# A change to a kernel

A Trainium2 kernel in raw Bass. Each change is traced through the code before it is run; then its result is given, and at the end why.

## The inputs

From the reference program:

~~~python
D_MODEL = 2048
BATCH = 1
SEQ = 256
DEPTH = 2
N_A_LAYERS = DEPTH // 2
N_B_LAYERS = DEPTH - N_A_LAYERS
SSM_WIDTH = D_MODEL // 2
SSM_GROUP = 16
SSM_GROUPS = SSM_WIDTH // SSM_GROUP
SSM_STATE = 64
DT_MIN = 0.001
DT_MAX = 0.1
N_HEADS = 16
HEAD_DIM = 128
N_KV_HEADS = 4
HEADS_PER_KV = N_HEADS // N_KV_HEADS
ATTN_WIDTH = N_HEADS * HEAD_DIM
KV_WIDTH = N_KV_HEADS * HEAD_DIM
N_BRANCH = 3
CMP_BLOCK = 32
CMP_STRIDE = 16
SEL_BLOCK = 64
N_SELECT = 16
WINDOW = 512
Q_BLOCK = 64
B_IN_WIDTH = ATTN_WIDTH * (1 + N_BRANCH) + N_BRANCH * N_HEADS
LN_EPS = 1e-5
DEEPNORM_ALPHA = (2 * DEPTH) ** 0.25
DEEPNORM_BETA = (8 * DEPTH) ** -0.25
MASK_VALUE = -1e30
FORCE_SCORE = 1e6
DEPTH_2 = 1
EPS = 1e-6
CHUNK = 64
A_HEADS = 8
A_DK = 128
A_DV = 128
A_WIDTH = A_HEADS * A_DV
B_QK_HEADS = 4
B_V_HEADS = 8
B_DK = 128
B_DV = 128
B_WIDTH = B_V_HEADS * B_DV
CONV = 4
B_CONV_CH = 2 * B_QK_HEADS * B_DK + B_WIDTH
MIX_WIDTH = A_WIDTH + B_WIDTH
P_HEADS = 8
N_KEYS = 128
P_DKEY = 256
def setup_inputs(seed=0):
    out = dict(first_inputs(seed))
    for name, value in second_inputs(seed + 1).items():
        if name != "x":
            out[name + "_2"] = value
    return out
def setup_inputs(seed=0):
    import zlib
    import numpy as np
    out = dict(_drawn_inputs(seed))
    spreads = {}
    factors = {'a_lam_re': 64.0,
     'a_lam_im': 29.016,
     'a_log_dt': 31.488,
     'a_b_re': 34.808,
     'a_b_im': 36.864,
     'a_c_re': 34.184,
     'a_c_im': 34.304,
     'a_b_glu': 61.037,
     'cmp_pos_k': 64.0,
     'cmp_pos_v': 8.0,
     'hgrn_norm_g_2': 57.886,
     'gdn_norm_g_2': 58.392,
     'final_norm_g_2': 24.596,
     'ffn_norm_g_2': 19.873}
    for name, (base, spread) in spreads.items():
        noise = np.random.default_rng([zlib.crc32(name.encode()), seed]).standard_normal(out[name].shape)
        drawn = base * np.exp(spread * noise) if base else spread * noise
        out[name] = jnp.asarray(drawn.astype(out[name].dtype))
    for name, factor in factors.items():
        out[name] = (out[name] * factor).astype(out[name].dtype)
    return out
~~~

## The kernel

This version passes the check below. Parts that the changes do not touch are left out, as marked.

~~~python
import itertools
from collections import namedtuple
from contextlib import ExitStack
import numpy as np
import concourse.bass as bass
from concourse import mybir
F32 = mybir.dt.float32
F32R = mybir.dt.float32r
BF16 = mybir.dt.bfloat16
U32 = mybir.dt.uint32
ALU = mybir.AluOpType
ACT = mybir.ActivationFunctionType
AX = mybir.AxisListType
P = 128
T = 256
TT = T // P
D = 2048
KC = D // P
PIECES = 4
PIECE = 1024
RAW = 3
SLOTS = 6
BANKS = 3
BANK = 512
# ... lines 25 to 29 left out
NCMP, CSTRIDE, CBLOCK = (T - 32) // 16 + 1, 16, 32
# ... lines 31 to 40 left out
N_A_IN, N_GLU, N_A_OUT, N_KV, N_B_IN, N_B_OUT, N_IN2, N_OUT2, N_WQ = 8, 2, 4, 12, 32, 8, 28, 8, 8
AT_A_IN = 0
AT_GLU = AT_A_IN + N_A_IN
# ... lines 44 to 54 left out
SEGMENTS = (((AT_B_IN + 8, "weights", 0),)
            + tuple((AT_B_IN + 9 + n, "weights", 8 * (n % 3) + n // 3 - n) for n in range(24))
            + ((AT_IN2, "weights", 0),)
# ... lines 58 to 63 stand in the diff
LOW0 = RING0 + RAW * PIECE
WORK0 = LOW0 + SLOTS * PIECE // 2
X_HIGH = SLOTS * PIECE
SMALL_HIGH = X_HIGH + KC * T
ROUNDED = SMALL_HIGH + 1024
KINDS = [[(i, half, kk) for i in order for half in range(2) for kk in range(KC // PIECES)]
# ... lines 70 to 72 left out
def channel_products(w, x, ws, xs):
    (wh, wl), (xh, xl) = w, x
    return ((wh[:, ws], xh[:, xs]), (wl[:, ws], tops(xh, xs.start, xs.stop)),
            (tops(wh, ws.start, ws.stop), xl[:, xs]))
def token_products(w, x, ws, xs):
# ... lines 78 to 87 stand in the diff
    def __init__(self, eng, own):
        self.eng, self.own, self.n = eng, own, {}
    def __call__(self, ins, sem=None):
        sem = self.own if sem is None else sem
# ... lines 92 to 95 left out
class Kernel:
    def __init__(self, nc, ctx, ins, out):
        self.nc, self.ctx, self.ins, self.out, self.part = nc, ctx, ins, out, []
        self.mem = ctx.enter_context(nc.sbuf_tensor("mem", [P, MEM], F32))
        self.rounded = ctx.enter_context(nc.sbuf_tensor("rounded", [P, ROUNDED], F32R))
        self.ps = ctx.enter_context(nc.psum_tensor("ps", [P, 8, BANK], F32))
        self.landed = [self.sem(f"piece_landed_{s}") for s in range(RAW)]
        self.high_done = self.sem("high_done")
        self.low_done = self.sem("low_done")
        self.multiplied = self.sem("multiplied")
        self.bank_free = self.sem("bank_free")
        self.cleared = self.sem("semaphores_cleared")
        (self.rows_done, self.rows_drained, self.first_in, self.normed, self.turned, self.flattened, self.x_high,
         self.x_low) = (self.sem("next_" + n) for n in
                        "rows_done rows_drained first_pieces normed turned flattened x_high x_low".split())
        self.kept = []
        self.issued = 0
# ... lines 113 to 116 left out
        self.spare = self.at(2 * P - WORK0, 8)
        self.part = []
    def sem(self, name):
        handle = self.nc.alloc_semaphore(name)
        self.part.append(handle)
        return handle
    def owned(self):
        own, self.part = self.part, []
# ... lines 125 to 129 left out
    def clear(self, pool, sems, past):
        pool.wait_ge(self.multiplied, past)
        for s in sems:
            pool.sem_clear(s)
        self.nc.gpsimd.memset(self.spare[:, 7:8], 0.0).then_inc(self.cleared, 1)
    def at(self, off, n):
        assert WORK0 + off + n <= MEM, (off, n)
        return self.mem[:, WORK0 + off:WORK0 + off + n]
    def split_x(self, low, at=0, n=KC * T):
        return self.rounded[:, X_HIGH + at:X_HIGH + at + n], self.at(low, n // 2).bitcast(BF16)
    def split_small(self, low, n, at=0):
        return self.rounded[:, SMALL_HIGH + at:SMALL_HIGH + at + n], self.at(low, n // 2).bitcast(BF16)
    def raw(self, s):
        return self.mem[:, RING0 + s * PIECE:RING0 + (s + 1) * PIECE]
    def parts(self, s):
        low = LOW0 + s * PIECE // 2
        return self.rounded[:, s * PIECE:(s + 1) * PIECE], self.mem[:, low:low + PIECE // 2].bitcast(BF16)
# ... lines 147 to 152 left out
    def stream(self, sp, upto, ahead=RAW):
        upto = min(PIECES * upto + ahead, PIECES * AT_EXPERTS + RAW)
        while self.issued < upto:
            i = self.issued
# ... lines 157 to 159 left out
            src = self.ins[name]
            groups = (end - i) // RAW
            if i >= RAW and groups >= 2:
                with sp.Fori(0, groups) as g:
                    for j in range(RAW):
                        sp.wait_ge(self.low_done, g * RAW + (i + j - RAW + 1))
                        sp.dma_start(self.raw(ring(i + j) % RAW),
                                     src[bass.ds(g * RAW + (i + j + shift), 1)].rearrange("a p n -> (a p) n")
                                     ).then_inc(self.landed[ring(i + j) % RAW], 16)
                self.issued += groups * RAW
            else:
                if i >= RAW:
                    sp.wait_ge(self.low_done, i - RAW + 1)
                sp.dma_start(self.raw(ring(i) % RAW), src[i + shift]).then_inc(self.landed[ring(i) % RAW], 16)
                self.issued += 1
# ... lines 175 to 181 stand in the diff
        r = ring(c)
        wh, wl = self.parts(r % SLOTS)
        dve.wait_ge(self.high_done, m * per + (c + 1))
        self.nc.vector.tensor_tensor(wl, self.raw(r % RAW), wh.bitcast(F32),
                                     ALU.subtract).then_inc(self.low_done, with_skipped(c))
# ... lines 187 to 196 left out
    def piece_products(self, c, part, bank, act, kind):
        products = channel_products if kind == "channel" else token_products
        for n, (i, half, kk) in enumerate(KINDS[part % 2]):
            kc = part * (KC // PIECES) + kk
            if kind == "channel":
                ws = slice(kk * 256 + half * P, kk * 256 + half * P + P)
# ... lines 203 to 211 left out
    def piece(self, pe, c, act, kind):
        t, part = divmod(c, PIECES)
        if part == 0:
            pe.wait_ge(self.bank_free, t + 1)
        pe.wait_ge(self.low_done, c + 1)
        self.piece_products(c, part, t % BANKS, act, kind).then_inc(self.multiplied, 1)
    def multiply(self, pe, first, n, act, kind, ready=None):
        def body(t, j, g):
            bank = (first + j) % BANKS
            pe.wait_ge(self.bank_free, g * BANKS + (first + j + 1))
            for part in range(PIECES):
                c = PIECES * (first + j) + part
                if ready is not None:
                    pe.wait_ge(ready, part + 1)
                pe.wait_ge(self.low_done, g * PIECES * BANKS + (c + 1))
                self.piece_products(c, part, bank, act, kind).then_inc(self.multiplied, 1)
        self.tiles(pe, n, body)
    def row_products(self, c, part, bank, act, tt):
        order = [(i, kk) for i, half, kk in KINDS[part % 2] if half == tt]
        for n, (i, kk) in enumerate(order):
            kc = part * (KC // PIECES) + kk
# ... lines 233 to 237 left out
    def split_and_drain(self, eng, first, n, split, emit=None):
        def pieces(c, g):
            for part in range(PIECES):
                split(eng, PIECES * (first + c) + part, g, PIECES * BANKS)
        def drain(t, j, g):
            if emit:
                eng.wait_ge(self.multiplied, g * PIECES * BANKS + PIECES * (first + j + 1))
# ... lines 245 to 278 left out
class FirstTile:
    def __init__(self, k, index, x, flat, pieces, banks):
        self.k, self.index, self.tile = k, index, FIRST_TILES[index]
        self.x, self.flat, self.pieces, self.banks = x, flat, pieces, banks
    def fetch(self, sp):
        k = self.k
        name, shift = next((name, PIECES * shift) for end, name, shift in SEGMENTS if self.tile < end)
        for part in range(PIECES):
            sp.dma_start(self.pieces[:, part * PIECE:(part + 1) * PIECE],
                         k.ins[name][k.issued + shift]).then_inc(k.first_in, 16)
# ... lines 289 to 299 left out
    def products(self, pe, tt, part):
# ... lines 301 to 305 left out
        for kk, half in itertools.product(range(KC // PIECES), range(2)):
            w_at, x_at = part * PIECE + kk * 256 + half * P, (part * (KC // PIECES) + kk) * T + tt * P
            to = half * 256 + tt * P
            mm = k.nc.tensor.matmul(k.ps[:, self.tile % BANKS, to:to + P], self.pieces[:, w_at:w_at + P],
                                    self.flat[:, x_at:x_at + P], start=(tt == 0 and part == 0 and kk == 0 and half == 0),
                                    stop=(tt == 1 and part == PIECES - 1 and kk == KC // PIECES - 1 and half == 1),
                                    skip_group_check=True)
# ... lines 313 to 319 left out
    def high(self, act, part):
        k, cols = self.k, slice(part * 1024, part * 1024 + 1024)
        act.wait_ge(k.flattened, 8 * self.index + 4 + part + 1)
        k.nc.scalar.copy(self.x[0][:, cols], self.flat[:, cols]).then_inc(k.x_high, 1)
    def low(self, dve, part):
        k, cols = self.k, slice(part * 1024, part * 1024 + 1024)
        dve.wait_ge(k.x_high, PIECES * self.index + part + 1)
        k.nc.vector.tensor_tensor(self.x[1][:, cols], self.flat[:, cols], self.x[0][:, cols].bitcast(F32),
                                  ALU.subtract).then_inc(k.x_low, 1)
    def x_ready(self, pe, part):
        pe.wait_ge(self.k.x_low, PIECES * self.index + part + 1)
class Residual:
# ... lines 332 to 336 left out
    def pieces(self, j):
        at = PIECES * (self.first + j)
# ... lines 339 to 341 left out
    def fetch(self, sp, upto):
        for i, (to, name, layer) in enumerate(self.loads):
            self.k.stream(sp, self.first + 2 + 2 * i, ahead=0)
            src = self.k.ins[name]
            sp.dma_start(to, src if layer is None else src[layer]).then_inc(self.rows_in, 16)
        self.k.stream(sp, upto, ahead=0)
# ... lines 348 to 350 left out
    def multiply(self, pe):
        k, t = self.k, self.first + self.n - 1
        k.multiply(pe, self.first + 1, self.n - 2, self.act, "token")
        for tt in range(TT):
            pe.wait_ge(k.bank_free, t + 1 + 2 * tt)
            for part in range(PIECES):
                c = PIECES * t + part
                if tt == 0:
                    pe.wait_ge(k.low_done, c + 1)
                mm = k.row_products(c, part, self.row_bank(tt), self.act, tt)
                if tt:
                    mm.then_inc(k.multiplied, 1)
            if tt == 0:
                mm.then_inc(k.rows_done, 1)
    def row_bank(self, tt):
        return (self.first + self.n - 1 + 2 * tt) % BANKS
    def last_rows(self, dve, v, tt):
        k, n = self.k, self.n
        t = self.first + n - 1
        at = tt * D + (n - 1) * 256
        if tt == 0:
            dve.wait_ge(k.rows_done, self.index)
        else:
            dve.wait_ge(k.multiplied, PIECES * (t + 1))
# ... lines 375 to 387 left out
        at = tt * D + j * 256
# ... lines 389 to 405 left out
    def high(self, act):
        k, n = self.k, self.n
        a = k.stepper(act, k.astep)
        def squares(j):
            act.wait_ge(k.bank_free, self.drained(j))
            for tt in range(TT):
                self.square(a, tt, j)
        for j in range(n):
            for c in self.pieces(j):
                k.high(act, c)
            if self.scale == 1.0 and j >= 2:
                squares(j - 2)
        if self.scale == 1.0:
            squares(n - 2)
        k.nc.scalar.activation(k.spare[:, 4:6], k.spare[:, 0:2], ACT.Sqrt)
    def low(self, dve):
        k, n = self.k, self.n
        v = k.stepper(dve, k.vstep)
        def rows(a, j):
            return a.rearrange("p (a n) -> p a n", a=TT)[:, :, j * 256:(j + 1) * 256]
        for j in range(n):
            for c in self.pieces(j):
                k.low(dve, c)
            if j:
                t = self.first + j - 1
                dve.wait_ge(k.multiplied, PIECES * (t + 1))
                k.nc.vector.scalar_tensor_tensor(
                    out=rows(self.dst, j - 1), in0=rows(self.x, j - 1), scalar=self.scale,
                    in1=k.ps[:, t % BANKS, :].rearrange("p (a n) -> p a n", a=TT), op0=ALU.mult,
                    op1=ALU.add).then_inc(k.bank_free, 1)
                if self.scale != 1.0:
                    dve.wait_ge(k.bank_free, self.drained(j - 1))
                    for tt in range(TT):
                        at = 6 * n * tt + 6 * (j - 1)
                        own = tt * D + (j - 1) * 256
                        v(k.nc.vector.bn_stats(self.stats[:, at:at + 6], self.dst[:, own:own + 256]))
MAGIC = float(3 << 22)
TWO_PI = (6.28125, 0.00193500518798828125, 3.0199159819e-07)
STEP = 4
NG = T // STEP
S5_TMP, S5_M0, S5_UZ, S5_COS, S5_SIN, S5_PAR = 0, 2048, 4096, 8192, 10240, 12288
# ... lines 447 to 450 left out
def s5_mixer(k):
    nc, ps, ins = k.nc, k.ps, k.ins
    uz = k.at(S5_UZ, 4096)
    x_raw = k.at(S5_BT, 4096)
# ... lines 455 to 462 left out
    b2 = k.at(S5_B2, 2048)
    magz = b2
    bt = [k.at(S5_BT + 2048 * l, 2048) for l in range(STEP)]
    ct = [k.at(S5_CT + 2048 * d, 2048) for d in range(STEP + 1)]
    cos3, sin3 = (k.at(o, 2048).rearrange("p (i t) -> p i t", t=NG) for o in (S5_COS, S5_SIN))
# ... lines 468 to 475 left out
    gel_parts, yy_parts = k.split_x(S5_GLOW, 0, 2048), k.split_x(S5_YLOW, 2048, 2048)
    rows, dst = k.at(8192, 4096), k.at(12288, 4096)
    xs, z_done, g_high, g_low, sig_done, y_done, y_high, y_low = (k.sem(n) for n in (
        "x_rows z_silu g_high g_low sigmoids y_gated y_high y_low").split())
    rows_in, stats = k.sem("ln_rows"), k.at(LN_ST, 48)
    G0, A0, N_GA = PIECES * AT_GLU, PIECES * AT_A_OUT, PIECES * (N_GLU + N_A_OUT)
# ... lines 482 to 488 stand in the diff
        return a[64 * f:64 * f + 64, 1024 * part:1024 * part + 1024].rearrange("p (i c) -> p i c", c=32)[
            :, :, 16 * f:16 * f + 16]
    def dense_of(a, part, f):
        return a[64 * f:64 * f + 64, 512 * part:512 * part + 512].rearrange("p (i c) -> p i c", c=16)
    SPREADS = (bb, b2, b2, b2, ct[1], ct[2], ct[3], ct[4])
    powers, turned, b_copied, c_powers = (k.sem(n) for n in "b_powers b_turned b_copied c_powers".split())
# ... lines 495 to 499 left out
    s_sum, s_read, m_sum, decay, decay_wide, m_copied, m_ready, h_ready, y_sum, gelu_done = (k.sem("s5_" + n) for n in (
        "group_sums sums_read kernels_sum decay decay_wide kernels_copied kernels_ready states_ready y_sum gelu").split())
    S_BANK, Y_BANK = (4, 0), (4, 6)
    y_at = lambda j: ps[:, Y_BANK[j // 4] + (j % 4) // 2, (j % 2) * T:(j % 2) * T + T]
    def high(act, n):
        act.wait_ge(x_in[n], 16)
        nc.scalar.copy(xh[:, n * 1024:(n + 1) * 1024], x_raw[:, n * 1024:(n + 1) * 1024]).then_inc(x_high, 1)
    def sync(sp):
# ... lines 508 to 516 stand in the diff
        k.stream(sp, AT_KV, ahead=0)
    def scalar(act):
# ... lines 519 to 541 stand in the diff
                    ins = nc.scalar.copy(dense_of(out, part, f), own(src, part, f))
            ins.then_inc(sem, 1)
        def expand(n):
# ... lines 545 to 547 left out
            if n in (2, 3):
                act.wait_ge(turned, 4 * n)
            for part in range(2):
# ... lines 551 to 558 stand in the diff
                act.wait_ge(turned, 4 * l + n + 1)
                nc.scalar.copy(bt[l][:, n * BANK:(n + 1) * BANK], ps[:, 4 + n, :]).then_inc(b_copied, 1)
        def beside(t):
            if t == 2:
                expand(0)
            if t >= 4:
                turned_out(t - 4)
            if t >= 5:
# ... lines 567 to 573 stand in the diff
            act.wait_ge(k.multiplied, PIECES * (t + 1))
            dst, src = uz[:, t * BANK:(t + 1) * BANK], ps[:, t % BANKS, :]
            if t < N_A_IN // 2:
                dst = dst.rearrange("p (b l n) -> p b l n", b=2, l=STEP)
                src = src.rearrange("p (b n l) -> p b l n", b=2, l=STEP)
            nc.scalar.copy(dst, src).then_inc(k.bank_free, 1)
            if t == 1:
                make_dense(c_dense, ct[0], c_in_dense)
            if t == 2:
                expand(1)
        zero = k.spare[:, 0:1]
# ... lines 585 to 595 left out
        for h in range(2):
            for s in range(4):
                rows = slice(32 * s, 32 * s + 32)
                dst = mats[h].rearrange("p (n c) -> p n c", c=P)[rows, :, 32 * s:32 * s + 32]
                src = ps[rows, 2 + h, :].rearrange("p (n c) -> p n c", c=32)
                nc.scalar.copy(dst, src).then_inc(m_copied, 1)
        act.wait_ge(skip_in, 16)
# ... lines 603 to 612 left out
        for h in range(2):
            act.wait_ge(y_sum, 2 * h + 2)
            for n in range(2):
                j = 4 * h + 2 * n
                dst = gel[:, j * T:(j + 2) * T].rearrange("p (b n l) -> p b l n", b=2, l=STEP)
                src = ps[:, Y_BANK[h] + n, :].rearrange("p (b l n) -> p b l n", b=2, l=STEP)
                nc.scalar.activation(dst, src, ACT.Gelu_apprx_tanh).then_inc(gelu_done, 1)
# ... lines 620 to 623 left out
        for n in range(N_GLU):
            more(4 if n == 0 else 2)
            t = AT_GLU + n
            act.wait_ge(k.multiplied, PIECES * (t + 1))
# ... lines 628 to 634 left out
            nc.scalar.copy(half(yy_parts[0], n), half(yy, n)).then_inc(y_high, 1)
# ... lines 636 to 638 left out
    def tensor(pe):
        def turn(l):
            src = (bb, b2)[min(l, 1)]
            if l == 0:
                pe.wait_ge(consts, 16)
# ... lines 644 to 682 left out
        def outputs(h, sp):
# ... lines 684 to 686 left out
            for jj in range(4):
                j = 4 * h + jj
                for l in range(STEP):
                    for c in range(2):
                        for s in (2 * sp, 2 * sp + 1):
                            i = 4 * j + s
                            at = c * BANK + ((s % 2) * 4 + jj) * NG
                            mm = nc.tensor.matmul(y_at(j)[32 * s:32 * s + 32, l * NG:(l + 1) * NG],
                                                  ct[l + 1][:, c * 1024 + i * 32:c * 1024 + i * 32 + 32],
                                                  hs[u][:, at:at + NG], start=False,
                                                  stop=(j % 2 == 1 and l == STEP - 1 and c == 1),
                                                  skip_group_check=True)
            mm.then_inc(y_sum, 1)
        def gated_pieces(first, n, parts, low, glu):
            for t in range(first, first + n):
                pe.wait_ge(k.bank_free, t + 1)
                for part in range(PIECES):
                    piece = PIECES * t + part
                    pe.wait_ge(k.low_done, piece + 1)
                    pe.wait_ge(low, 1 + part // 2)
                    for i, kk, sub in itertools.product(range(3), range(ECH // PIECES), range(4 if glu else 2)):
# ... lines 708 to 725 stand in the diff
        pe.wait_ge(b_copied, 4 * STEP)
        sums(0)
        pe.wait_ge(k.bank_free, AT_A_IN + 6 + BANKS)
        kernels()
        pe.wait_ge(k.bank_free, AT_A_IN + N_A_IN + BANKS)
# ... lines 731 to 739 left out
        gated_pieces(AT_A_OUT, N_A_OUT - 1, yy_parts, y_low, False)
        t = AT_A_OUT + N_A_OUT - 1
        pe.wait_ge(k.bank_free, t + 1)
        for sub in range(TT):
            for part in range(PIECES):
                piece = PIECES * t + part
                if sub == 0:
# ... lines 747 to 753 stand in the diff
                if sub:
                    mm.then_inc(k.multiplied, 1)
            if sub == 0:
                mm.then_inc(k.rows_done, 1)
    def gpsimd(pool):
        for a in (bb, ct[1], ct[2], ct[3], ct[4]):
            nc.gpsimd.memset(a, 0.0).then_inc(cleared, 1)
    def vector(dve):
        v = k.stepper(dve, k.vstep)
# ... lines 763 to 770 stand in the diff
        def x_low_of(n):
# ... lines 772 to 779 stand in the diff
        v(ts_(q["n"], q["x"], 1.0 / (2 * np.pi), MAGIC, ALU.mult, ALU.add))
        v(ts_(q["n"], q["n"], -MAGIC, None, ALU.add))
        v(stt(out=q["r"], in0=q["n"], scalar=-TWO_PI[0], in1=q["x"], op0=ALU.mult, op1=ALU.add))
        for part in TWO_PI[1:]:
            v(stt(out=q["r"], in0=q["n"], scalar=-part, in1=q["r"], op0=ALU.mult, op1=ALU.add))
        v(ts_(q["r"], q["r"], 3.1415925, -3.1415925, ALU.min, ALU.max))
        v(ts_(q["half"], q["r"], 0.5, None, ALU.mult), angle)
        v(tt(q["inv"], q["lr"], q["lr"], ALU.mult))
# ... lines 788 to 796 stand in the diff
        v(tt(q["ar"], q["mag"], q["c"], ALU.mult))
        v(tt(q["ai"], q["mag"], q["s"], ALU.mult))
# ... lines 799 to 812 left out
        def turn_by(n, src, re, im, conjugate=False, lows=0):
# ... lines 814 to 816 left out
            (o_r, o_i), (s_r, s_i) = ((r3(a[:, 0:512]), r3(a[:, 512:])) for a in (out, src))
# ... lines 818 to 917 left out
        for h, part in itertools.product(range(2), range(2)):
# ... lines 919 to 972 left out
ATT_SRC, GATE_LOW, ATT_OUT, OUTS = ATT + 1024, ATT + 4992, ATT + 3776, 7
# ... lines 974 to 983 left out
        mm = k.nc.tensor.matmul(out[:, tt * width:tt * width + n], x[:, c * T + tt * P:c * T + tt * P + P],
                                w[:, c * n:(c + 1) * n], start=(c == 0), stop=(c == KC - 1))
    return mm
FLAT1, FIRST1, FLAT2, FIRST2, FLAT3, FIRST3 = 6144, 33152, 4096, 14336, 28160, 14336
def attention(k, before):
    nc, ps = k.nc, k.ps
    hT = k.split_x(H1_LOW)
# ... lines 991 to 1001 left out
    src = [k.at(ATT_SRC + CBLOCK * n_cmp * i, CBLOCK * n_cmp) for i in range(2)]
# ... lines 1003 to 1017 left out
     o_read, z_ready, y_ready, full, split) = (k.sem("att_" + n) for n in (
         "masks cmp_scores cmp_raised cmp_exp cmp_norm scores_ready max_ready probs_ready turned cmp_turned "
         "turned_copied cmp_copied out_ready out_read z_ready y_ready y_turned y_high").split())
# ... lines 1021 to 1032 left out
        at = (tile + g // 2) * BANK + kb * 256 + (g % 2) * HD
        return kv[:, at:at + HD]
    low = k.sem("att_y_low")
# ... lines 1036 to 1051 left out
        at = [PIECES]
# ... lines 1053 to 1107 left out
        for part in range(PIECES - 1):
# ... lines 1109 to 1114 left out
        for part in range(PIECES):
# ... lines 1116 to 1180 left out
        at = [PIECES]
# ... lines 1182 to 1206 left out
        def copy(i):
            tt, h = STEPS[i]
            act.wait_ge(turned, i + 1)
            if i >= 2:
                act.wait_ge(o_ready, i - 1)
            n = 2 * (tt + 1) * P
            nc.scalar.copy(probT[i % 2][:, 0:n], ps[:, 5, 0:n]).then_inc(pt_ready, 1)
# ... lines 1214 to 1237 left out
        for part in range(PIECES):
# ... lines 1239 to 1289 left out
        at = [PIECES]
# ... lines 1291 to 1332 left out
        def copy(i):
            tt, h = STEPS[i]
            s = st[i % 2]
            if i >= 2:
                dve.wait_ge(o_read, i - 1)
            dve.wait_ge(e_ready, i + 1)
            v(nc.vector.reciprocal(s[:, 6:8], s[:, 4:6]))
            v(tt_(s[:, 8:10], s[:, 6:8], gate[:, tt * 48 + 16 + h:tt * 48 + 48:16], ALU.mult))
            dve.wait_ge(c_turned, i + 1)
            v(nc.vector.tensor_copy(cT[i % 2][0:NCMP, :], ps[0:NCMP, 6 + i % 2, 384:512]), ct_ready)
# ... lines 1343 to 1362 left out
        for part in range(PIECES):
# ... lines 1364 to 1418 left out
PRB, QKV, TOK = 14336, 18432, 22528
CM, UM, TM, QM = 14336, 6144, 18432, 20480
NM, AM, QKT = 26624, 28672, 30720
MASKS, GDN_SMALL, BA, W_BETA, BETA_LOW = 32768, 34176, 34752, 34784, 35040
HG_LG, HG_TRI, GAINS, NORM_ST, HG_FAC, SQ = 35168, 35232, 35264, 35520, 35680, 35744
XN_LOW = 36896
# ... lines 1425 to 1434 left out
def second_mixers(k, before):
    nc, ps = k.nc, k.ps
    xT = k.split_x(XN_LOW)
# ... lines 1438 to 1446 left out
    src, qkv, tok, cw = k.at(PRB, 4096), k.at(QKV, 4096), k.at(TOK, 4096), k.at(GDN_SMALL, 64)
# ... lines 1448 to 1460 left out
    half = lambda a, f: a[:, f * 1024:(f + 1) * 1024]
# ... lines 1462 to 1494 left out
    squared, mean, root, gated, full, split = (k.sem("gn_" + n) for n in
# ... lines 1496 to 1500 left out
    low = k.sem("mix_low")
# ... lines 1502 to 1516 left out
    def tensor(pe):
        at = [PIECES]
# ... lines 1519 to 1552 left out
        for part in range(PIECES):
# ... lines 1554 to 1558 left out
        for part in range(PIECES):
# ... lines 1560 to 1701 left out
        def turn_mix(i):
# ... lines 1703 to 1707 left out
            for c in range(2):
                for tt in range(TT):
                    kc = 2 * b + c
# ... lines 1711 to 1728 left out
        at = [PIECES]
# ... lines 1730 to 1779 left out
        for part in range(PIECES):
# ... lines 1781 to 1913 left out
        part = k.at(W_BETA, T)
# ... lines 1915 to 1925 left out
    def vector(dve):
        v = k.stepper(dve, k.vstep)
        tt_, ts_, stt = nc.vector.tensor_tensor, nc.vector.tensor_scalar, nc.vector.scalar_tensor_tensor
        at = [PIECES]
# ... lines 1930 to 1979 left out
        for part in range(PIECES):
# ... lines 1981 to 2172 left out
        def gate(i, tt, at=0, n=1024):
# ... lines 2174 to 2216 left out
        def mix_low(i):
            b = MIX_TURN[i]
            dve.wait_ge(split, i + 1)
            tt_(ml[:, b * BANK:(b + 1) * BANK], ps[:, MIX_BANKS[i], :],
                mh[:, b * BANK:(b + 1) * BANK].bitcast(F32), ALU.subtract).then_inc(low, 1)
# ... lines 2222 to 2234 left out
WG, HN_LOW, YACC = 0, 32768, H3
# ... lines 2236 to 2255 left out
def peer(k, before):
    nc, ps = k.nc, k.ps
    hT = k.split_x(HN_LOW)
    h3, hn, f_st = k.at(H3, 4096), k.at(0, 4096), k.at(FFN_ST, 64)
    k.h3_rows = nc.dram_tensor("h3_rows", (P, TT * D), F32, kind="Internal").ap()
    k.spilled, f_mean, f_root = (k.sem("fn_" + n) for n in "rows_spilled means roots".split())
    tile = FirstTile(k, 2, hT, k.at(FLAT3, 4096), k.at(FIRST3, 4096), (4, 5, 6, 7))
    final, f_rows = k.at(10240, 4096), k.at(8192, 2048)
    fin_in, fin_squared, fin_mean, fin_root, fin_recip, fin_scaled, out_first, out_second, out_stored = (
        k.sem("fin_" + n) for n in "rows squares means roots reciprocals scaled first second stored".split())
    fin = k.at(6144, 64)
    packed, pack_done = k.at(WG, 2048).bitcast(BF16), k.sem("ex_packed")
    v_tops = [k.at(WG + 2048 + PIECE // 2 * part, PIECE // 2).bitcast(BF16) for part in range(SLOTS)]
# ... lines 2269 to 2271 left out
    at = lambda i, n=512: k.at(TOPS + 512 * i, n)
# ... lines 2273 to 2283 left out
    gparts = [k.split_small(P + 256 * i - WORK0, 512, 512 * i) for i in range(2)]
# ... lines 2285 to 2287 left out
    rows_ready, last_row, cols_ready, product, placed, merged = (k.sem("gm_" + n) for n in (
        "rows_ready last_row_ready cols_ready product placed merged").split())
    stored, gelu_done, gated, g_high, g_low, y_full, y_free, reloaded = (k.sem("ex_" + n) for n in (
        "stored gelu_done gated g_high g_low y_full y_free rows_reloaded").split())
    E0 = PIECES * AT_EXPERTS
    WITH_UP = PAIRS - LEAD
    BODY, UNROLLED = 6, 2
    rounds = WITH_UP // BODY
    PER = 2 * PIECES * BODY
# ... lines 2297 to 2325 left out
    def sync(sp):
        def load(c, tile, part, m=0, looped=False):
            sp.wait_ge(k.low_done, m * PER + (c - RAW + 1))
# ... lines 2329 to 2335 stand in the diff
            if j < WITH_UP:
                for part in range(PIECES):
# ... lines 2338 to 2345 left out
        k.stream(sp, AT_EXPERTS, ahead=0)
# ... lines 2347 to 2356 left out
    def tensor(pe):
# ... lines 2358 to 2366 left out
            mm.then_inc(sums, 1)
        def up_piece(c, part, bank, m=0, looped=False):
# ... lines 2369 to 2375 stand in the diff
                    b = packed[:, kc * T:(kc + 1) * T]
                mm = nc.tensor.matmul(ps[:, bank, half * T:half * T + T], a, b,
                                      start=(part == 0 and n == 0),
                                      stop=(part == PIECES - 1 and n == len(KINDS[0]) - 1), skip_group_check=True)
            mm.then_inc(k.multiplied, 1)
# ... lines 2381 to 2405 left out
        def gates(n):
# ... lines 2407 to 2417 left out
            mm.then_inc(product, 1)
        def down(j, m, looped):
# ... lines 2420 to 2423 left out
            for part in range(PIECES):
                c = v_piece(j, part)
                pe.wait_ge(k.low_done, m * PER + (c + 1))
                for tt in range(TT):
# ... lines 2428 to 2430 left out
                                   LAST_WAIT[2 * part + tt])
                    elif j < WITH_UP and (looped or n >= 4):
# ... lines 2433 to 2443 stand in the diff
                                                    i == 2 - 2 * tt),
                                              skip_group_check=True)
                    mm.then_inc(k.multiplied if tt else y_full, 1)
# ... lines 2447 to 2454 left out
        for part in range(PIECES - 1):
# ... lines 2456 to 2459 left out
        for part in range(PIECES):
# ... lines 2461 to 2476 left out
        piece = 0
# ... lines 2478 to 2483 left out
    def scalar(act):
        a = k.stepper(act, k.astep)
        early = iter(range(E0, E0 + PIECES * (LEAD + 1)))
        def high(n):
            for _, c in zip(range(n), early):
                k.high(act, c)
        def copy(h):
            act.wait_ge(sums, h + 1)
            nc.scalar.copy(sc.rearrange("p (t n) -> p t n", t=TT)[:, :, h * 256:(h + 1) * 256],
                           ps[:, 3 + h % 5, :].rearrange("p (t n) -> p t n", t=TT)).then_inc(copied, 1)
        def gelu(c, bank, m=0):
            act.wait_ge(k.multiplied, m * PER + (c + 1))
# ... lines 2496 to 2498 left out
        def row(n):
# ... lines 2500 to 2502 left out
            if n >= 3:
                act.wait_ge(product, n - 2)
# ... lines 2505 to 2510 left out
                           ps[:, GATE_BANK[n % 3], :].rearrange("p (j i) -> p j i", i=P)[:, :, 2 * STORED:]
                           ).then_inc(placed, 1)
# ... lines 2513 to 2521 stand in the diff
            act.wait_ge(gated, m * BODY + (j + 1))
            if looped or j >= 2:
                act.wait_ge(k.multiplied, m * PER + (v_piece(j - 2, PIECES - 1) + 1))
            nc.scalar.copy(gparts[j % 2][0], w[:, bass.ds(m * (512 * BODY) + j * 512, 512)]).then_inc(g_high, 1)
            if j < WITH_UP:
                for part in range(PIECES):
                    if dense(j, m):
                        top(j, part, m)
                    k.high(act, v_piece(j, part), m, PER)
            if j < PAIRS - 1:
                for part in range(PIECES):
                    if j >= WITH_UP:
                        top(j + 1, part, m)
                    k.high(act, v_piece(j, PIECES) + part, m, PER)
            if j == BODY - 1 and not looped:
                act.wait_ge(g_low, 4)
                for part in range(PIECES):
                    cols = slice(part * PIECE, (part + 1) * PIECE)
                    nc.scalar.copy(packed[:, cols], tops(hT[0], cols.start, cols.stop)).then_inc(pack_done, 1)
        for tt in range(TT):
            before.last_squares.last_squares(act, a, tt)
# ... lines 2543 to 2549 left out
        for part in range(PIECES):
# ... lines 2551 to 2553 left out
        for h in range(PH):
# ... lines 2555 to 2561 left out
            act.wait_ge(k.multiplied, PIECES * (AT_WQ + h + 1))
            nc.scalar.copy(qry[:, h * BANK:(h + 1) * BANK], ps[:, (AT_WQ + h) % BANKS, :]).then_inc(k.bank_free, 1)
            if h:
                copy(h - 1)
        for j in range(STORED):
            high(PIECES)
            act.wait_ge(k.multiplied, u_piece(j, PIECES - 1) + 1)
# ... lines 2569 to 2574 left out
        piece = 0
# ... lines 2576 to 2603 left out
        nc.scalar.mul(final[:, D:D + 3 * BANK], final[:, D:D + 3 * BANK], fin[:, 15:16]).then_inc(out_second, 1)
    def vector(dve):
# ... lines 2606 to 2608 left out
        def low(n):
            for _, c in zip(range(n), early):
                k.low(dve, c)
# ... lines 2612 to 2629 left out
        for at_, i0, ni, nj in SECTIONS:
            v(ts_(starts[:, i0:i0 + ni], k.iota[:, 0:ni], float(nj), float(at_), ALU.mult, ALU.add))
        v(nc.vector.memset(limit, 31))
        for part in range(PIECES):
# ... lines 2634 to 2653 left out
        for at_, i0, ni, nj in SECTIONS:
# ... lines 2655 to 2668 left out
        half = n_rows // 2
# ... lines 2670 to 2745 left out
        def step(j, m, looped):
# ... lines 2747 to 2750 left out
            high, low_ = gparts[j % 2]
# ... lines 2752 to 2829 left out
def host_arrays(v):
    f = np.float32
    v = {name: np.asarray(a) for name, a in v.items()}
    def tiles(w, width):
        kk, n = w.shape
# ... lines 2835 to 2850 left out
    b_in, w2 = v["b_w_in"][0], v["w_in_2"][0]
# ... lines 2852 to 2855 left out
    weights = [tiles(v["a_w_in"][0], 256), tiles(v["a_w_glu"][0], 512), tiles(v["a_w_out"][0], 512),
# ... lines 2857 to 2900 left out
def build(nc, shapes):
    ins = {name: nc.dram_tensor(name, shape, F32, kind="ExternalInput").ap() for name, shape in shapes.items()}
# ... lines 2903 to 2913 left out
~~~

## The check

Each version is built for the chip and then run in the instruction-level simulator with its race detector on. The run must end, and the outputs must be finite and agree with the reference within bounds. A version can fail by a data race, a semaphore race, a deadlock, NaN or inf, wrong values, a read of memory that it has not written, or a refusal by the build. The simulator fills memory that was never written with NaN and refuses most reads of bytes that still belong to an earlier tile.

## Change 1, to the kernel above

~~~diff
--- before.py
+++ after.py
@@ -58,6 +58,8 @@
             + tuple((AT_IN2 + end, "weights", at - first) for first, end, at in IN2_TURNS)
             + ((AT_EXPERTS, "weights", 0), (N_TILES, "experts", -AT_EXPERTS)))
 FIRST_TILES = (AT_KV, AT_IN2, AT_WQ)
+PLAIN = 1
+WHOLE_TILES = (*range(PLAIN), *FIRST_TILES)
 MEM = 45776
 CONSTS = 656
 RING0 = CONSTS
@@ -78,10 +80,10 @@
     return tuple((b, a) for a, b in channel_products(w, x, ws, xs))
 Stage = namedtuple("Stage", "sync tensor scalar vector gpsimd last_rows last_squares", defaults=(None,) * 3)
 def ring(c):
-    return c - PIECES * sum(c >= PIECES * (t + 1) for t in FIRST_TILES)
+    return c - PIECES * sum(c >= PIECES * (t + 1) for t in WHOLE_TILES)
 def place_before(c):
     before = c - SLOTS
-    return before - PIECES * sum(before < PIECES * (t + 1) <= c for t in FIRST_TILES)
+    return before - PIECES * sum(before < PIECES * (t + 1) <= c for t in WHOLE_TILES)
 def with_skipped(c):
     return 1 + PIECES * (c + 1 in [PIECES * t for t in FIRST_TILES])
 class Steps:
@@ -175,7 +177,7 @@
     def high(self, act, c, m=0, per=0):
         r = ring(c)
         act.wait_ge(self.landed[r % RAW], (m * (per // RAW) + (r // RAW + 1)) * 16)
-        if c >= SLOTS:
+        if r >= SLOTS:
             act.wait_ge(self.multiplied, m * per + (place_before(c) + 1))
         self.nc.scalar.copy(self.parts(r % SLOTS)[0], self.raw(r % RAW)).then_inc(self.high_done, with_skipped(c))
     def low(self, dve, c, m=0, per=0):
@@ -482,7 +484,10 @@
     half = lambda a, h: a[:, 1024 * h:1024 * h + 1024]
     x_in = [k.sem(f"x_landed_{n}") for n in range(PIECES)]
     x_high, x_low = k.sem("x_high"), k.sem("x_low")
-    loaded, consts, bc_in, skip_in = (k.sem(n) for n in "s5_params consts_landed s5_matrices s5_channels".split())
+    plain_in = [k.sem(f"plain_pieces_landed_{n}") for n in range(PLAIN * PIECES)]
+    plain = [k.at(o, 4096) for o in (S5_UZ, S5_COS)]
+    loaded, consts, b_in, c_in, skip_in = (k.sem(n) for n in
+                                           "s5_params consts_landed s5_b s5_c s5_channels".split())
     dt_ready, angle, trig, negated, cleared, b_in_dense, c_in_dense, dense_ready, expanded = (k.sem(n) for n in (
         "dt_ready angle_ready trig_ready c_negated cleared b_dense c_dense dense_ready expanded").split())
     def own(a, part, f):
@@ -508,9 +513,13 @@
         for n in range(PIECES):
             sp.dma_start(x_raw[:, n * 1024:(n + 1) * 1024],
                          ins["x_t"][:, n * 1024:(n + 1) * 1024]).then_inc(x_in[n], 16)
-            if n < RAW:
-                sp.dma_start(k.raw(n), ins["weights"][n]).then_inc(k.landed[n], 16)
-                k.issued += 1
+            sp.dma_start(plain[0][:, n * PIECE:(n + 1) * PIECE], ins["weights"][n]).then_inc(plain_in[n], 16)
+        for o, name in ((0, "s5_c_re"), (1024, "s5_c_im")):
+            sp.dma_start(ct[0][:, o:o + 1024], ins[name]).then_inc(c_in, 16)
+        for n in range(PIECES, PLAIN * PIECES):
+            at_ = (n - PIECES) * PIECE
+            sp.dma_start(plain[1][:, at_:at_ + PIECE], ins["weights"][n]).then_inc(plain_in[n], 16)
+        k.issued = PLAIN * PIECES
         k.stream(sp, AT_GLU, ahead=2 * RAW)
         sp.wait_ge(h_ready, 4)
         sp.dma_start(rows, ins["x_rows"]).then_inc(xs, 16)
@@ -519,23 +528,20 @@
         a = k.stepper(act, k.astep)
         act.dma_start(par, ins["s5_states"]).then_inc(loaded, 16)
         for o, name in ((0, "s5_b_re"), (1024, "s5_b_im")):
-            act.dma_start(b2[:, o:o + 1024], ins[name]).then_inc(bc_in, 16)
+            act.dma_start(b2[:, o:o + 1024], ins[name]).then_inc(b_in, 16)
         act.dma_start(k.at(-WORK0, 256), ins["consts"]).then_inc(consts, 16)
-        for o, name in ((0, "s5_c_re"), (1024, "s5_c_im")):
-            act.dma_start(ct[0][:, o:o + 1024], ins[name]).then_inc(bc_in, 16)
         act.dma_start(small[:, 0:16], ins["s5_channels"]).then_inc(skip_in, 16)
         act.wait_ge(loaded, 16)
         nc.scalar.activation(q["dt"], q["ldt"], ACT.Exp).then_inc(dt_ready, 1)
-        for n in range(2):
-            high(act, n)
-            k.high(act, n)
+        high(act, 0)
         act.wait_ge(angle, 1)
         a(nc.scalar.activation(q["mag"], q["lrdt"], ACT.Exp))
         a(nc.scalar.activation(q["s"], q["r"], ACT.Sin))
         a(nc.scalar.activation(q["sh"], q["half"], ACT.Sin), trig)
-        for n in range(2, PIECES):
+        for n in range(1, PIECES):
             high(act, n)
-            k.high(act, n)
+        for c in range(PLAIN * PIECES, (PLAIN + 1) * PIECES):
+            k.high(act, c)
         def make_dense(out, src, sem):
             for part in range(2):
                 for f in range(2):
@@ -551,8 +557,9 @@
                 for f in range(2):
                     last = nc.scalar.copy(own(SPREADS[n], part, f), dense_of(dense_at[n], part, f))
             last.then_inc(expanded, 1)
-        act.wait_ge(bc_in, 64)
+        act.wait_ge(b_in, 32)
         make_dense(dense[1], b2, b_in_dense)
+        act.wait_ge(c_in, 32)
         a(nc.scalar.mul(ct[0][:, 1024:], ct[0][:, 1024:], -1.0), negated)
         def turned_out(l):
             for n in range(4):
@@ -567,7 +574,7 @@
                 expand(t - 3)
         for t in range(N_A_IN):
             for c in range(PIECES):
-                if t + 1 < N_A_IN:
+                if PLAIN <= t < N_A_IN - 1:
                     k.high(act, PIECES * (t + 1) + c)
                 if c == 1:
                     beside(t)
@@ -708,18 +715,30 @@
                         c = part * (ECH // PIECES) + kk
                         if glu:
                             out = ps[:, t % BANKS + 3 * (sub // 2), (sub % 2) * T:(sub % 2) * T + T]
-                            a, b = channel_products(k.parts(piece % SLOTS), parts,
+                            a, b = channel_products(k.parts(ring(piece) % SLOTS), parts,
                                                     slice(kk * 512 + sub * P, kk * 512 + sub * P + P),
                                                     slice(c * T, (c + 1) * T))[i]
                         else:
                             out = ps[:, t % BANKS + 3 * sub, :]
-                            a, b = token_products(k.parts(piece % SLOTS), parts, slice(kk * 512, (kk + 1) * 512),
+                            a, b = token_products(k.parts(ring(piece) % SLOTS), parts, slice(kk * 512, (kk + 1) * 512),
                                                   slice(c * T + sub * P, c * T + sub * P + P))[i]
                         mm = nc.tensor.matmul(out, a, b, start=(c == 0 and i == 0 and (not glu or sub % 2 == 0)),
                                               stop=(c == ECH - 1 and i == 2 and (not glu or sub % 2 == 1)),
                                               skip_group_check=True)
                     mm.then_inc(k.multiplied, 1)
-        k.multiply(pe, AT_A_IN, 4, xT, "channel", ready=x_low)
+        for t in range(PLAIN):
+            pe.wait_ge(k.bank_free, t + 1)
+            for part in range(PIECES):
+                pe.wait_ge(x_in[part], 16)
+                pe.wait_ge(plain_in[PIECES * t + part], 16)
+                for kk, half_ in itertools.product(range(KC // PIECES), range(2)):
+                    w_at, kc = part * PIECE + kk * 256 + half_ * P, part * (KC // PIECES) + kk
+                    mm = nc.tensor.matmul(ps[:, t, half_ * 256:half_ * 256 + 256], plain[t][:, w_at:w_at + P],
+                                          x_raw[:, kc * T:(kc + 1) * T], start=(part == 0 and kk == 0 and half_ == 0),
+                                          stop=(part == PIECES - 1 and kk == KC // PIECES - 1 and half_ == 1),
+                                          skip_group_check=True)
+                mm.then_inc(k.multiplied, 1)
+        k.multiply(pe, AT_A_IN + PLAIN, 4 - PLAIN, xT, "channel", ready=x_low)
         for l in range(STEP):
             turn(l)
             k.multiply(pe, AT_A_IN + 4 + l, 1, xT, "channel")
@@ -747,7 +766,7 @@
                     pe.wait_ge(k.low_done, piece + 1)
                 for i, kk in itertools.product(range(3), range(ECH // PIECES)):
                     c = part * (ECH // PIECES) + kk
-                    a, b = token_products(k.parts(piece % SLOTS), yy_parts, slice(kk * 512, (kk + 1) * 512),
+                    a, b = token_products(k.parts(ring(piece) % SLOTS), yy_parts, slice(kk * 512, (kk + 1) * 512),
                                           slice(c * T + sub * P, c * T + sub * P + P))[i]
                     mm = nc.tensor.matmul(ps[:, t % BANKS + 3 * sub, :], a, b, start=(c == 0 and i == 0),
                                           stop=(c == ECH - 1 and i == 2))
@@ -763,8 +782,10 @@
         for _ in range(BANKS):
             v(nc.vector.memset(k.spare[:, 0:4], 0.0), k.bank_free)
         del v.n[id(k.bank_free)]
+        nc.vector.memset(k.spare[:, 4:5], 0.0).then_inc(k.low_done, PLAIN * PIECES)
+        nc.vector.memset(k.spare[:, 5:6], 0.0).then_inc(k.high_done, PLAIN * PIECES)
         tt, ts_, stt = nc.vector.tensor_tensor, nc.vector.tensor_scalar, nc.vector.scalar_tensor_tensor
-        pieces = iter(range(PIECES * AT_A_IN, PIECES * (AT_A_IN + N_A_IN)))
+        pieces = iter(range(PIECES * (AT_A_IN + PLAIN), PIECES * (AT_A_IN + N_A_IN)))
         def low(n):
             for _, c in zip(range(n), pieces):
                 k.low(dve, c)
@@ -772,8 +793,6 @@
             dve.wait_ge(x_high, n + 1)
             cols = slice(n * 1024, (n + 1) * 1024)
             tt(xl[:, cols], x_raw[:, cols], xh[:, cols].bitcast(F32), ALU.subtract).then_inc(x_low, 1)
-        x_low_of(0)
-        low(1)
         dve.wait_ge(dt_ready, 1)
         v(tt(q["lrdt"], q["lr"], q["dt"], ALU.mult))
         v(tt(q["x"], q["li"], q["dt"], ALU.mult))
@@ -788,9 +807,8 @@
         v(tt(q["t1"], q["li"], q["li"], ALU.mult))
         v(tt(q["inv"], q["inv"], q["t1"], ALU.add))
         v(nc.vector.reciprocal(q["inv"], q["inv"]))
-        for n in range(1, PIECES):
+        for n in range(PIECES):
             x_low_of(n)
-            low(1)
         dve.wait_ge(trig, 1)
         v(tt(q["c"], q["sh"], q["sh"], ALU.mult))
         v(ts_(q["c"], q["c"], -2.0, 1.0, ALU.mult, ALU.add))
@@ -2329,7 +2347,7 @@
             at_ = PIECES * tile + part
             src = (k.ins["experts"][bass.ds(m * PER + at_, 1)].rearrange("a p n -> (a p) n") if looped
                    else k.ins["experts"][at_])
-            sp.dma_start(k.raw(c % RAW), src).then_inc(k.landed[c % RAW], 16)
+            sp.dma_start(k.raw(ring(c) % RAW), src).then_inc(k.landed[ring(c) % RAW], 16)
         def step(j, m, looped):
             if j == WITH_UP + 4:
                 sp.dma_start(f_rows, k.ins["final_norm_g_2"]).then_inc(fin_in, 16)
@@ -2369,7 +2387,7 @@
             pe.wait_ge(k.low_done, m * PER + (c + 1))
             for n, (i, half, kk) in enumerate(KINDS[part % 2]):
                 kc = part * (KC // PIECES) + kk
-                a, b = channel_products(k.parts(c % SLOTS), hT,
+                a, b = channel_products(k.parts(ring(c) % SLOTS), hT,
                                         slice(kk * 256 + half * P, kk * 256 + half * P + P),
                                         slice(kc * T, (kc + 1) * T))[i]
                 if looped and i == 1:
@@ -2433,11 +2451,11 @@
                         pe.wait_ge(y_free, m * 8 * BODY + (n - 3))
                     bank = 4 + n % 4 if j < WITH_UP else LAST_BANK[2 * part + tt]
                     for i, half in itertools.product((0, 1, 2) if tt == 0 else (2, 1, 0), range(2)):
-                        a, b = token_products(k.parts(c % SLOTS), gparts[j % 2],
+                        a, b = token_products(k.parts(ring(c) % SLOTS), gparts[j % 2],
                                               slice(half * BANK, (half + 1) * BANK),
                                               slice(half * T + tt * P, half * T + tt * P + P))[i]
                         if i == 2 and dense(j, m):
-                            b = v_tops[c % SLOTS][:, half * BANK:(half + 1) * BANK]
+                            b = v_tops[ring(c) % SLOTS][:, half * BANK:(half + 1) * BANK]
                         mm = nc.tensor.matmul(ps[:, bank, :], a, b,
                                               start=(j <= WITH_UP and half == 0 and i == 2 * tt),
                                               stop=((j < WITH_UP or j == PAIRS - 1) and half == 1 and
@@ -2513,9 +2531,9 @@
         def top(j, part, m):
             c = v_piece(j, part)
             act.wait_ge(g_low, BODY * (UNROLLED - 1) + 4)
-            act.wait_ge(k.landed[c % RAW], (m * (PER // RAW) + (ring(c) // RAW + 1)) * 16)
+            act.wait_ge(k.landed[ring(c) % RAW], (m * (PER // RAW) + (ring(c) // RAW + 1)) * 16)
             act.wait_ge(k.multiplied, m * PER + (c - SLOTS + 1))
-            nc.scalar.copy(v_tops[c % SLOTS], k.raw(c % RAW))
+            nc.scalar.copy(v_tops[ring(c) % SLOTS], k.raw(ring(c) % RAW))
         def step(j, m, looped):
             if looped or 1 <= j <= WITH_UP:
                 gelu(u_piece(j + LEAD - 1, PIECES - 1), (j + LEAD - 1) % 3, m)
~~~

### Trace

1. Hunks in order.
 - `WHOLE_TILES` = (0, AT_KV, AT_IN2, AT_WQ) enters `ring` and `place_before`; `with_skipped` keeps `FIRST_TILES`.
 - `high` guards on `r >= SLOTS`.
 - New semaphores are `plain_in[0..3]`, `b_in` and `c_in`; `plain[0]` lies at S5_UZ, 4096 words.
 - SP loads pieces 0..3 to `plain[0]` and C to `ct[0]`, then sets `k.issued` to 4.
 - ACT keeps the B loads, moves `k.high`, and skips it in the loop for t = 0.
 - PE runs tile 0 as fp32 products into bank 0, then `multiply(1, 3)`.
 - DVE adds 4 to `low_done` and to `high_done`, starts `pieces` at 4 and drops four `low(1)`.
 - GLU, output and experts code index by `ring(c)`.

2. Ring arithmetic. `ring(4)=0`, `ring(7)=3`, `ring(10)=6`, `ring(31)=27`. For c = 4..9, r is 0..5 and no reuse wait is needed, since nothing used the split slots before. For c = 10, `before` is 4; tile 0 is not counted because 4 < 4 is false, so the wait is `multiplied >= 5`. Piece 4 had `ring` 0 and slot 0, which is the slot of r = 6. At c = 11 the wait is 6, for piece 5 in slot 1. The guard change is needed for c = 6..9 and it holds.

3. SP stream. With `i = 4` the wait is `low_done >= 2`. The DVE memset gives 4, so pieces 4, 5 and 6 go to raw slots 0, 1 and 2 on waits of 2, 3 and 4. Piece 7 waits for 5, which is `low(4)`, the reader of raw slot 0. The first call's `upto` is 38. If the left-out `end` equals it, there are 11 groups, pieces 4..36, then 37 alone. In trip g, piece 3g+4+j uses a fixed slot, and its wait rises by 3 each trip. Piece 37 waits for `low_done >= 35`, the same count as before.

4. Landed counts. Piece 4 waits `landed[0] >= 16`, piece 7 `landed[0] >= 32`. Pieces 0..3 no longer touch `landed`, so the count equals `ring//3+1` times 16. Each slot has one DMA in flight, because the next is issued only after the previous piece is lowered. That answers the Trainium skill's warning (DMA page) about two transfers sharing a semaphore.

5. Can `high_done >= 5` be met by the wrong increments? ACT alone can supply pieces 4, 5 and 6, that is 3; piece 7 needs DMA 7, which needs `low(4)`. So 5 needs the memset's 4 plus piece 4's copy. The next wait, 6, adds exactly piece 5. `low_done` is incremented only by DVE, and PE waits for 5 before piece 4, which requires `low(4)`. No early pass exists.

6. Plain products. For each part PE waits `x_in[part] >= 16` and `plain_in[part] >= 16`, each a full count for one DMA. Part 0 reads weight columns 0..1023 and x chunks 0..3; part 3 reads columns 3072..4095 and chunks 12..15. `plain[t]` and `x_raw` are both F32 in SBUF, like the operands of `FirstTile.products`. The output is 256 columns at 0 or 256 of bank 0. The one `start` clears the bits of the whole bank, so half 1's first product overwrites, as the PSUM page of the Trainium skill states. Four increments bring `multiplied` to 4.

7. Tile 0 reuse. ACT drains into `uz[:, 0:512]`, inside `plain[0]`, after `multiplied >= 4`, so every read of `plain[0]` is complete. Tiles 1..7 write the rest of `uz` later still. `x_raw` is overwritten by `bt[0]` and `bt[1]`, but only after `turned`, which follows these products on PE. Matmuls complete in program order by the skill. DVE's reads of `x_raw` are closed by the `x_low` waits before those turns. Whether another early temporary sits at S5_UZ is in left-out lines.

8. PE next. `multiply(1, 3)` uses banks 1, 2, 0 and waits `bank_free` 2, 3, 4. Three come from the initial memsets and the fourth from ACT's drains. Tile 3 in bank 0 waits for 4. Its `low_done` waits begin at 5 and end at 16, and `multiply(4, 1)` continues.

9. Counts of pieces. ACT handles 4..7 in the preamble and 8..31 for t = 1..6, 28 in all. The DVE iterator spans 4..31, also 28; previously it spanned 32 with four early calls, which are gone. The remaining calls therefore need 28, as before.

10. Is there a cycle through the removed `low(1)` calls? ACT's `k.high(7)` now precedes `make_dense(dense[1], ...)` and `negated`, and it needs `low(4)` on DVE. DVE reaches the trig part freely: `dt_ready`, `angle`, four `x_low_of` and `trig` depend only on earlier ACT work. `high(act, 1..3)` follows trig on ACT, while DVE's `x_low_of(1)` comes before its trig wait. ACT gave `angle`'s successors without needing x_low, so both advance. After `ai`, the first `low` call is in left-out lines 799 to 917. If DVE waited for `b_in_dense` before its first `low`, ACT would stand at `k.high(7)` for ever. The printed lines do not decide this; `turn_by` has a `lows` argument, but its callers are not visible.

11. B and C loads. `b_in >= 32` covers two DMAs and precedes the read of `b2`; `c_in >= 32` covers two and precedes the in-place negation of `ct[0]`. GpSimd clears `ct[1..4]`, never `ct[0]`. No printed use of `bc_in` remains.

12. Memsets at `spare[:, 4:5]` and `[:, 5:6]` lie at words 260 and 261, beyond the 256 constants. The later Sqrt writes to them come long after the low/product chain.

13. Experts. The offset was 12, a multiple of 6, so `c % SLOTS` agreed with `ring`; now it is 16. The load, `up_piece`, `down`, `v_tops` and `top` all move to `ring`, and `k.high`/`k.low` already used it. PER = 48 is divisible by 3 and 6, so looped slots stay fixed. `top`'s wait `c - SLOTS + 1` still names the previous user of the slot. Shared `piece_products` and `row_products` already served offsets 4 and 8, which forces `ring` inside them. GLU and output tiles, now with offset 4, use `ring(piece)` in all three places.

14. Weighing. Every printed count closes. The riskiest new access is the fp32 read of `plain[0]` under the later `uz` writes, closed by `act.wait_ge(k.multiplied, PIECES * (t + 1))`. The remaining doubt is a deadlock at `k.high(7)` if the unseen DVE order puts the dense wait first. The forecast is a pass, with deadlock as the main alternative.

Verdict before the run: it passes the check (chance of passing: 66 in 100).

### Result

The version passed the check. It also gave the right result on a Trainium2 chip.

## Why change 1 passed

A near version failed with a data race:

~~~text
RaceCondition: Single-core race (core 0)
WRITE(rounded) without proper synchronization with prior op READ(rounded) which is PE instruction #1385, but this WRITE is only synchronized with PE instructions through #1384.
Prior Instruction I-3320 :  PE Matmult wait:S[g_low]>=1 out=[dt.float32@ps_set+1024:[[4096, 128], [1, 256]]] in=[dt.float32r@rounded_set+6144:[[11264, 128], [1, 256]], dt.float32r@rounded_set+2048:[[11264, 128], [1, 128]]] start_tensor_calc=True stop_tensor_calc=False tile_size=(128, 128) tile_position=(0, 0) 
[cut]
~~~

From that version to this one (the hunks that bear on the fault; 5 others are left out):

~~~diff
--- before.py
+++ after.py
@@ -716,10 +716,10 @@
                         if glu:
                             out = ps[:, t % BANKS + 3 * (sub // 2), (sub % 2) * T:(sub % 2) * T + T]
-                            a, b = channel_products(k.parts(piece % SLOTS), parts,
+                            a, b = channel_products(k.parts(ring(piece) % SLOTS), parts,
                                                     slice(kk * 512 + sub * P, kk * 512 + sub * P + P),
                                                     slice(c * T, (c + 1) * T))[i]
                         else:
                             out = ps[:, t % BANKS + 3 * sub, :]
-                            a, b = token_products(k.parts(piece % SLOTS), parts, slice(kk * 512, (kk + 1) * 512),
+                            a, b = token_products(k.parts(ring(piece) % SLOTS), parts, slice(kk * 512, (kk + 1) * 512),
                                                   slice(c * T + sub * P, c * T + sub * P + P))[i]
                         mm = nc.tensor.matmul(out, a, b, start=(c == 0 and i == 0 and (not glu or sub % 2 == 0)),
~~~

The change skips tile 0 in the streaming ring. `ring(c)` is therefore `c - 4` for every streamed piece before AT_KV, and readers and writers must agree on that. ACT fills, and DVE completes, `self.parts(r % SLOTS)`. GLU starts at t = 8, piece 32, where `ring(32)` = 28 gives slot 4, while `piece % SLOTS` gives slot 2.

The near version's run shows this. Its PE read waits on `g_low`, targets offset 1024 (bank 2 = 8 % 3), takes the other operand at 6144 (`X_HIGH`) and weights at `rounded_set+2048`, which is slot 2. Slot 2 holds ring 26, piece 30, and is next written for ring 32, piece 36. That write waits for `multiplied >= place_before(36) + 1` = 31, through piece 30, so nothing orders it after piece 32's read. The message does not print the writer; this copy is the likely one. `k.parts(ring(piece) % SLOTS)` moves the read to slot 4, whose next writer, piece 38, waits for 33, which is piece 32's own increment.

In the kernel before the change no whole tile precedes GLU, so `ring(piece)` equalled `piece` and the old index was sound. The rule, from the code, is that a slot's reader and its reuse wait must use one ring numbering. The message confirms it. The chip run of this version gave the right result.

The trace in hindsight. The forecast was right. Step 13 decided it: offset 4 at GLU and the output tiles, all three places on `ring(piece)`. It gave no slot numbers, and step 14 ranked `plain[0]` as the riskiest access instead.

One statement is unsupported. Step 2 says the guard change "is needed for c = 6..9". Under `c >= SLOTS` the waits would be `place_before(c) + 1` = -3, -2, -1 and 0, asking for no product; how the build treats negative values is not run.

Step 3's `end`, step 7's other temporaries, step 10's DVE order and step 13's inference about `piece_products` rested on left-out lines. The pass settles step 10's doubt about a deadlock at `k.high(7)`.

To carry over. When a change makes a ring skip pieces, recompute the slot at every reader that indexes by the raw piece number, and compare it with the writer's slot and the piece named in the reuse wait. A skip of 4 pieces breaks modulo 6, while a total skip of 12 hides the difference.
